# A change to a kernel

A Trainium2 kernel in raw Bass. Each change is traced through the code before it is run; then its result is given, and at the end why.

## The inputs

From the reference program:

~~~python
D_MODEL = 2048
BATCH = 1
SEQ = 256
DEPTH = 1
N_META = 16
RWKV_HEAD = 64
RWKV_HEADS = D_MODEL // RWKV_HEAD
RWKV_DIM = RWKV_HEADS * RWKV_HEAD
DECAY_LORA = 96
ICL_LORA = 96
GATE_LORA = 256
DECAY_SCALE = math.exp(-0.5)
GN_EPS = 64e-5
POOL_WINDOWS = (2, 4, 8, 16)
POOL_GROUPS = len(POOL_WINDOWS)
POOL_DIM = D_MODEL // 2
POOL_GROUP_DIM = POOL_DIM // POOL_GROUPS
N_BRANCHES = 2
RWKV_SPLITS = (RWKV_DIM, RWKV_DIM, RWKV_DIM, DECAY_LORA, ICL_LORA, GATE_LORA)
RWKV_COLS = sum(RWKV_SPLITS)
IN_COLS = RWKV_COLS + POOL_DIM + N_BRANCHES * D_MODEL
PEER_HEADS = 8
PEER_TOPK = 16
N_KEYS = 128
N_EXPERTS = N_KEYS * N_KEYS
PEER_KEY_DIM = 256
PEER_HALF = PEER_KEY_DIM // 2
PEER_BLOCK = 128
DN_ALPHA = (2.0 * DEPTH) ** 0.25
DN_BETA = (8.0 * DEPTH) ** -0.25
LN_EPS = 1e-5
kernel_name = 'hybrid_rwkv7_pool_peer_deepnorm'
_drawn_inputs = setup_inputs
def setup_inputs(seed: int = 0) -> dict:
    key = jax.random.key(seed)
    ks = iter(jax.random.split(key, 40))
    nrm = lambda shape, scale: jax.random.normal(next(ks), shape, jnp.float32) * scale
    uni = lambda shape, lo, hi: jax.random.uniform(next(ks), shape, jnp.float32, lo, hi)
    L, D = DEPTH, D_MODEL
    return {
        'x': nrm((BATCH, SEQ, D), 1.0),
        'meta_tokens': nrm((N_META, D), 1.0),
        'ln_in_g': 1.0 + nrm((D,), 0.05),
        'ln_in_b': nrm((D,), 0.05),
        'w_in': nrm((L, D, IN_COLS), D ** -0.5),
        'mu_shift': uni((L, RWKV_COLS), 0.0, 1.0),
        'w0': uni((L, RWKV_DIM), -4.0, 2.0),
        'w_w2': nrm((L, DECAY_LORA, RWKV_DIM), DECAY_LORA ** -0.5),
        'a0': nrm((L, RWKV_DIM), 0.5),
        'w_a2': nrm((L, ICL_LORA, RWKV_DIM), ICL_LORA ** -0.5),
        'w_g2': nrm((L, GATE_LORA, RWKV_DIM), GATE_LORA ** -0.5),
        'k_k': 0.85 + nrm((L, RWKV_DIM), 0.05),
        'k_a': 1.0 + nrm((L, RWKV_DIM), 0.05),
        'r_k': nrm((L, RWKV_HEADS, RWKV_HEAD), 0.1),
        'gn_g': 1.0 + nrm((L, RWKV_DIM), 0.05),
        'gn_b': nrm((L, RWKV_DIM), 0.05),
        'w_pool': nrm((L, POOL_GROUPS, POOL_GROUP_DIM, POOL_GROUP_DIM), POOL_GROUP_DIM ** -0.5),
        'pool_scale': 1.0 + nrm((L, POOL_DIM), 0.1),
        'b_gate': nrm((L, N_BRANCHES, D), 0.1),
        'w_branch_a': nrm((L, RWKV_DIM, D), RWKV_DIM ** -0.5),
        'w_branch_b': nrm((L, POOL_DIM, D), POOL_DIM ** -0.5),
        'w_out': nrm((L, D, D), DN_BETA * D ** -0.5),
        'ln1_g': 1.0 + nrm((L, D), 0.05),
        'ln1_b': nrm((L, D), 0.05),
        'w_q_peer': nrm((L, D, PEER_HEADS * PEER_KEY_DIM), D ** -0.5),
        'sub_keys': nrm((L, 2, N_KEYS, PEER_HALF), PEER_HALF ** -0.5),
        'u_table': nrm((L, N_EXPERTS, D), D ** -0.5),
        'v_table': nrm((L, N_EXPERTS, D), DN_BETA),
        'ln2_g': 1.0 + nrm((L, D), 0.05),
        'ln2_b': nrm((L, D), 0.05),
    }
def setup_inputs(seed=0):
    import zlib
    import numpy as np
    out = dict(_drawn_inputs(seed))
    spreads = {}
    factors = {}
    for name, (base, spread) in spreads.items():
        noise = np.random.default_rng([zlib.crc32(name.encode()), seed]).standard_normal(out[name].shape)
        drawn = base * np.exp(spread * noise) if base else spread * noise
        out[name] = __import__('jax').numpy.asarray(drawn.astype(out[name].dtype))
    for name, factor in factors.items():
        out[name] = (out[name] * factor).astype(out[name].dtype)
    return out
~~~

## The kernel

This version passes the check below. Parts that the changes do not touch are left out, as marked.

~~~python
import concourse.bass as bass
from concourse import mybir
from contextlib import ExitStack
import numpy as np
F32 = mybir.dt.float32
I32 = mybir.dt.int32
U32 = mybir.dt.uint32
F32R = mybir.dt.float32r
ALU = mybir.AluOpType
ACT = mybir.ActivationFunctionType
AX = mybir.AxisListType
P = 128
D = 2048
KT = D // P
META = 16
SEQ = 256
T = META + SEQ
TT = SEQ // P
HEAD = 64
PAIRS = D // P
CH = 64
NCH = 5
TP = NCH * CH
PAD = TP - T
DECAY_LORA = ICL_LORA = 96
GATE_LORA = 256
DECAY = float(np.exp(-0.5))
GN_EPS = 64e-5
LN_EPS = 1e-5
LORA0 = 3 * D
POOL0 = LORA0 + DECAY_LORA + ICL_LORA + GATE_LORA
# ... lines 32 to 41 left out
C_IOTA = C_LEV + 64 * (LEVELS - 1 + 1)
NCONST = C_IOTA + 16
# ... lines 44 to 61 left out
 V_OMR, V_OMK, V_OMV, V_W0H, V_A0H, V_KAH, V_KAC) = range(19)
NRAW, NVEC = 12, 19
class Core:
    def __init__(self, nc, ctx):
        self.nc, self.ctx, self.sems = nc, ctx, []
    def sem(self, name, kept=False):
        s = self.nc.alloc_semaphore(name)
        if not kept:
            self.sems.append(s)
        return s
# ... lines 72 to 75 left out
    def sb(self, name, shape, dt=F32, ctx=None, side="left"):
        return (ctx or self.ctx).enter_context(self.nc.sbuf_tensor(name, shape, dt, side=side))
    def ps(self, name, shape, ctx):
        return ctx.enter_context(self.nc.psum_tensor(name, shape, F32))
    def open_weights(self, w, ctx):
        half = [P, KT // 2, P]
        self.w_raw, self.w_high, self.w_rest = ([self.sb(f"{n}{i}", half, ctx=ctx) for i in range(3)] for n in ("w_half", "w_half_high", "w_half_rest"))
        self.s_raw = [self.sem(f"w_half{i}", kept=True) for i in range(3)]
        self.s_rounded, self.s_split, self.s_used = (self.sem(n, kept=True) for n in ("w_half_rounded", "w_half_split", "w_half_used"))
# ... lines 85 to 87 left out
        self.merge_at = len(self.halves)
# ... lines 89 to 91 left out
    def load_half(self, sp, g):
        src, h, c0 = self.halves[g]
        wait(sp, self.s_split, g - 2)
        sp.dma_start(self.w_raw[g % 3][:], src[:, h * KT // 2:(h + 1) * KT // 2, c0:c0 + P]).then_inc(self.s_raw[g % 3], 16)
    def round_half(self, act, g):
        wait(act, self.s_used, g - 2)
        act.wait_ge(self.s_raw[g % 3], 16 * (g // 3) + 16)
        self.nc.scalar.copy(self.w_high[g % 3][:].bitcast(F32R), self.w_raw[g % 3][:]).then_inc(self.s_rounded, 1)
    def rest_half(self, dve, g):
        dve.wait_ge(self.s_rounded, g + 1)
        rest_bits(self.nc.vector, self.w_rest[g % 3][:], self.w_raw[g % 3][:], self.w_high[g % 3][:]).then_inc(self.s_split, 1)
def wait(eng, sem, value):
    if not isinstance(value, int) or value > 0:
        eng.wait_ge(sem, value)
def leading_bits(nc, high, x):
    return nc.vector.tensor_copy(high.bitcast(F32R), x)
def rest_bits(eng, low, x, high):
    return eng.tensor_tensor(low.bitcast(F32R), x, high, ALU.subtract)
def split(nc, high, low, x):
    leading_bits(nc, high, x)
    nc.vector.drain()
    return rest_bits(nc.vector, low, x, high)
def product(nc, out, wts, x, start, stop):
    (wh, wl), (xh, xl) = wts, x
# ... lines 116 to 151 stand in the diff
            nc.gpsimd.memset(raw[:], 0.0).then_inc(s_zero, 1)
            nc.gpsimd.memset(k.mu_lora[:], 0.0).then_inc(s_zero, 1)
            pool.wait_ge(s_zero, 2)
            rows = [mu] + [w[n][0].rearrange("(r c) -> r c", c=P) for n in ("w0", "a0", "k_k", "k_a")]
            rows += [w["r_k"][0].rearrange("(r two) c -> r (two c)", two=2)]
            rows += [w[n][0].rearrange("(r c) -> r c", c=P) for n in ("gn_g", "gn_b")]
            rows += [w["b_gate"][0].rearrange("b (r c) -> (b r) c", c=P), w["pool_scale"][0].rearrange("(r c) -> r c", c=P)]
            at = 0
            for r in rows:
                done = 0
                while done < r.shape[0]:
# ... lines 163 to 279 stand in the diff
    ("r", 1), ("Z", 1), ("u", 1), ("lw", 0), ("sp", 3), ("f", 6), ("e", 0),
    ("s", 1), ("W", 1), ("r", 2), ("Z", 2), ("u", 2), ("la", 0), ("sp", 4), ("f", 6),
    ("s", 2), ("W", 2), ("r", 3), ("Z", 3), ("u", 3), ("lg", 0), ("sp", 5), ("f", 6),
    ("ex", 0), ("s", 3), ("W", 3), ("r", 4), ("Z", 4), ("u", 4), ("nm", 0), ("f", 6), ("e", 1),
    ("s", 4), ("W", 4), ("Z", 5), ("bo", 0), ("yc", 0), ("ahead", 0), ("f", 4),
# ... lines 285 to 290 left out
def rwkv_stage(k, w):
    nc = k.nc
    with ExitStack() as ctx:
        sb = lambda name, shape: k.sb(name, shape, ctx=ctx)
        two = lambda name, shape: [sb(f"{name}{i}", shape) for i in range(2)]
        three = lambda name, shape: [sb(f"{name}{i}", shape) for i in range(3)]
        HK = KT // 2
# ... lines 298 to 323 left out
        q = {n: k.sem(f"r_{n}") for n in names}
        n_zero = 9
        ones = k.const[:, C_ONES:C_ONES + P]
        turn = k.const[:, C_IST:C_IST + CH]
# ... lines 328 to 330 left out
        s_ps, y_ps = ch[1][:, 0:CH], ch[1][:, P:P + SEQ]
        def mask(c0, n):
            return k.const[:, c0:c0 + CH].rearrange("p (c t) -> p c t", c=1).to_broadcast((P, n, CH))
# ... lines 334 to 339 left out
        def chunks(i):
            return range(1 if (1 << i) >= META else 0, NCH)
# ... lines 342 to 345 left out
                    if name in units and 0 <= p < (PAIRS + 4 if name in STREAM else PAIRS):
                        units[name](i, p, p % 2)
        Wg = w["w_g2"][0].rearrange("(j p) c -> p j c", p=P)
        block = ctx.enter_context(nc.Block())
# ... lines 350 to 356 stand in the diff
                                 (wg2[:], Wg[:, :, b * P:(b + 1) * P])):
                    sp.dma_start(dst, src).then_inc(q["lora_w"], 16)
            for g in range(PAIRS * 6, k.merge_at + 3):
                k.load_half(sp, g)
        @block.gpsimd
        def _(pool):
            for t in (*r, *kx, *v, sg, am):
                nc.gpsimd.memset(t[:, 0:PAD], 0.0).then_inc(q["zero"], 1)
            nc.gpsimd.memset(eps[:], GN_EPS).then_inc(q["zero"], 1)
        @block.tensor
        def _(pe):
            at = [0]
            def f(n, b, par):
                for _ in range(n):
                    tile, kt = divmod(at[0], KT)
                    g, kh = divmod(at[0], HK)
                    if g == k.merge_at:
                        return
                    if kt == 0:
                        wait(pe, q["shifted"], tile - 1)
                    if kh == 0:
                        pe.wait_ge(k.s_split, g + 1)
# ... lines 379 to 383 left out
            def lw(_, p, par):
                wait(pe, q["lora_w"], p * 48 + 48)
                wait(pe, q["tok"], p * 2)
                wait(pe, q["bonr"], p)
                nc.tensor.matmul(low[:, 0:T], ww2[:], k.lora[0:DECAY_LORA, 0, :], start=True, stop=True).then_inc(q["lora_mm"], 1)
            def la(_, p, par):
                wait(pe, q["sig"], p * 3 + 1)
                nc.tensor.matmul(low[:, 0:T], wa2[:], k.lora[0:ICL_LORA, 1, :], start=True, stop=True).then_inc(q["lora_mm"], 1)
# ... lines 392 to 400 left out
            def bo(_, p, par):
                wait(pe, q["nroot"], p + 1)
                wait(pe, q["rk"], p + 1)
                nc.tensor.matmul(low[:, 0:SEQ], ones, rk[:, CH:TP], start=True, stop=True).then_inc(q["bonus"], 1)
# ... lines 405 to 488 left out
                wait(pe, q["sqr"], p + 1)
                nc.tensor.matmul(var_ps, ones, ysq[:], start=True, stop=True).then_inc(q["var"], 1)
            schedule({"f": f, "lw": lw, "la": la, "lg": lg, "nm": nm, "bo": bo, "gr": gr, "rb": rb, "rk": rk_, "t": t,
                      "Z": Z, "W": W_, "r": r_, "u": u_, "s": s_, "gm": gm, "gv": gv})
# ... lines 493 to 499 stand in the diff
                    return
                o = (V_OMR, V_OMK, V_OMV)[i]
                t = (r, kx, v)[i][par]
                if i == 0:
# ... lines 504 to 507 left out
                nc.scalar.activation(t[:, real], pr[(3 * p + i) % 2][:, 0:T], ACT.Copy, scale=cur[par][:, o:o + 1]).then_inc(q["own"], 1)
            def kn_(_, p, par):
                wait(act, q["shifted"], p * 3 + 3)
                wait(act, q["st"], p)
                nc.scalar.activation(kn[:], kx[par][:], ACT.Copy, scale=cur[par][:, V_KK:V_KK + 1])
                wait(act, q["norm"], p)
                nc.scalar.activation(sq[:], kx[par][:], ACT.Square, scale=cur[par][:, V_KK:V_KK + 1]).then_inc(q["ksq"], 1)
            def lw(_, p, par):
                wait(act, q["csum"], p)
                wait(act, q["lora_mm"], p * 3 + 1)
                nc.scalar.activation(sg[:, real], low[:, 0:T], ACT.Tanh, scale=0.5, bias=cur[par][:, V_W0H:V_W0H + 1]).then_inc(q["sig"], 1)
            def la(_, p, par):
                wait(act, q["st"], p)
                wait(act, q["lora_mm"], p * 3 + 2)
                nc.scalar.activation(am[:, real], low[:, 0:T], ACT.Tanh, scale=0.5, bias=cur[par][:, V_A0H:V_A0H + 1]).then_inc(q["sig"], 1)
            def lg(_, p, par):
                wait(act, q["done"], p - 2)
                wait(act, q["lora_mm"], p * 3 + 3)
                nc.scalar.copy(gate[p % 3][:], low[:, 0:SEQ]).then_inc(q["sig"], 1)
            def ex(_, p, par):
# ... lines 528 to 532 left out
                nc.scalar.activation(pm[:], csm[:], ACT.Exp, scale=-DECAY).then_inc(q["exps"], 1)
            def nm(_, p, par):
                wait(act, q["st"], p)
                wait(act, q["norm"], p + 1)
                nc.scalar.activation(rn[:], low[:, 0:TP], ACT.Sqrt).then_inc(q["nroot"], 1)
            def ab(_, p, par):
                wait(act, q["shifted"], p * 3 + 3)
                wait(act, q["tok"], p * 2)
                nc.scalar.copy(vst[:], c3(v[par][:])).then_inc(q["vst"], 1)
            def t(j, p, par):
                wait(act, q["tok_mm"], p * 2 + j + 1)
                n = min(8, 3 * NCH - 2 - 8 * j) * CH
                dst = tok[par][:].rearrange("p a b -> p (a b)")[:, 8 * j * CH:8 * j * CH + n]
                nc.scalar.copy(dst, low[:, 0:n]).then_inc(q["tok"], 1)
            def r_(c, p, par):
                wait(act, q["rhs"], p * 5 + c + 1)
                nc.scalar.copy(rhs[:], rhs_ps).then_inc(q["rhsc"], 1)
            def u_(c, p, par):
                wait(act, q["U"], p * 5 + c + 1)
                nc.scalar.copy(u[:], u_ps).then_inc(q["Uc"], 1)
            def y(_, p, par):
                wait(act, q["done"], p)
                wait(act, q["Yo"], p * 4 + 4)
                nc.scalar.copy(yc[:], y_ps).then_inc(q["Yc"], 1)
# ... lines 557 to 559 left out
            def gv(_, p, par):
                wait(act, q["done"], p)
                wait(act, q["var"], p + 1)
                nc.scalar.activation(rstd[:], var_ps, ACT.Sqrt, scale=1.0 / HEAD, bias=eps[:, 0:1]).then_inc(q["vsqrt"], 1)
            def ge(_, p, par):
                wait(act, q["y"], p + 1)
                nc.scalar.copy(k.ya_high[:, p, :].bitcast(F32R), yc[:]).then_inc(q["yhigh"], 1)
            wait(act, q["zero"], n_zero)
            schedule({"ahead": sp_, "sp": sp_, "e": e, "kn": kn_, "lw": lw, "la": la, "lg": lg, "ex": ex, "nm": nm, "ab": ab, "t": t, "r": r_, "u": u_,
                      "yc": y, "gm": gm, "gv": gv, "ge": ge})
        @block.vector
# ... lines 571 to 577 stand in the diff
                n.tensor_copy(cur[par][:], k.vec[:, :, p]).then_inc(q["rm"], 1)
            def e(i, p, par):
                tile = 3 * p + i
                if p >= PAIRS:
                    if tile < k.merge_at // 2:
                        dve.wait_ge(k.s_used, 2 * tile + 2)
                        n.tensor_copy(k.pool_in[:, tile - 3 * PAIRS, :], pr[tile % 2][:, 0:T]).then_inc(q["shifted"], 1)
                    return
                m = (V_MUR, V_MUK, V_MUV)[i]
                t = (r, kx, v)[i][par][:, PAD + 1:]
                wait(dve, q["own"], p * 3 + i + 1)
                n.scalar_tensor_tensor(out=t, in0=pr[tile % 2][:, 0:T - 1], scalar=cur[par][:, m:m + 1], in1=t,
                                       op0=ALU.mult, op1=ALU.add).then_inc(q["shifted"], 1)
            def la(_, p, par):
                wait(dve, q["sig"], p * 3 + 1)
                n.tensor_scalar(sg[:, real], sg[:, real], 0.5, 0.5, ALU.mult, ALU.add)
                d()
                n.tensor_tensor_scan(cs[:], k.const[:, C_SCAN:C_SCAN + TP], sg[:], 0.0, ALU.mult, ALU.add)
# ... lines 596 to 598 left out
                n.tensor_tensor(csm[:], cs[:], sg[:], ALU.subtract).then_inc(q["csum"], 1)
# ... lines 600 to 608 left out
            def bo(_, p, par):
                wait(dve, q["bonus"], p + 1)
                n.tensor_tensor(bon[p % 3][:], low[:, 0:SEQ], v[par][:, CH:TP], ALU.mult).then_inc(q["bonr"], 1)
# ... lines 612 to 641 left out
            def Z(i, p, par):
                wait(dve, q["Z"], p * 5 + i)
                c0 = chunks(i).start
                n.tensor_tensor(zs[:, c0:], c3(inv[0][:, c0 * CH:TP]), mask(C_LEV + CH * i, NCH - c0), ALU.mult).then_inc(q["Zst"], 1)
            def W_(i, p, par):
                c0 = chunks(i).start
                add = slice(c0 * CH, TP)
# ... lines 649 to 656 left out
            def s_(c, p, par):
                if c < NCH - 1:
# ... lines 659 to 661 left out
                    if c:
                        ins = n.scalar_tensor_tensor(out=new, in0=s_ps, scalar=end, in1=spc[:], op0=ALU.mult, op1=ALU.add)
                    else:
                        ins = n.tensor_scalar(new, s_ps, end, None, ALU.mult)
# ... lines 666 to 712 left out
def row_broadcast(v):
    return v.rearrange("(a d) -> a d", a=1).to_broadcast((P, D))
def merge_stage(k, w):
    nc = k.nc
    groups = len(POOL_WINDOWS)
    with ExitStack() as ctx:
        HK = KT // 2
# ... lines 720 to 722 left out
        ps = [[k.ps(f"merge_ps{i}{n}", [P, 512], ctx) for n in range(4)] for i in range(2)]
        wm, sums = k.pool_mix, k.pool_sums
        s_wm, s_pd, s_mix = k.sem("pool_wm"), k.sem("pool_d"), k.sem("pool_mixed")
# ... lines 726 to 728 left out
        block = ctx.enter_context(nc.Block())
# ... lines 730 to 732 left out
        def _(sp):
            for g in range(groups):
                sp.dma_start(wm[:, g, :, :], w["w_pool"][0, g].rearrange("(j p) d -> p j d", p=P)).then_inc(s_wm, 16)
            for g in range(first + 3, last):
                k.load_half(sp, g)
                if g == first + 12:
                    for i in range(2):
                        sp.dma_start(k.out_raw[i][:], w["w_out"][0].rearrange("(k p) c -> p k c", p=P)[:, 4 * i:4 * i + 4, 0:512]).then_inc(k.s_out_w[i], 16)
        @block.tensor
        def _(pe):
            def tile(m, n, xs):
                hs = [j for j, (o, _) in enumerate(parts) if o == n]
                for j in hs:
                    g = first + m * PARTS + j
                    pe.wait_ge(k.s_split, g + 1)
                    for kh in range(HK):
                        kt = parts[j][1] * HK + kh
# ... lines 750 to 752 left out
            def mix():
                pe.wait_ge(s_wm, 16 * groups)
                for g in range(groups):
                    pe.wait_ge(s_pd, g + 1)
                    for j in range(2):
                        for i in range(2):
                            mm = nc.tensor.matmul(mixed(2 * g + j), wm[:, g, i, j * P:(j + 1) * P], k.pool_in[:, 2 * g + i, META:T],
                                                  start=(i == 0), stop=(i == 1))
                        mm.then_inc(s_mix, 1)
# ... lines 762 to 775 left out
        def _(act):
            for m in range(KT):
                for j, (n, h) in enumerate(parts):
# ... lines 779 to 784 left out
                    if n < 2 and h == 1:
                        wait(act, s_done, m - 1)
                        act.wait_ge(k.s_used, g + 1)
                        nc.scalar.activation(gt[m % 2][:, n, :], ps[m % 2][n][:, 0:SEQ], ACT.Sigmoid,
                                             bias=k.vec[:, V_BG0 + n, m:m + 1]).then_inc(s_gate, 1)
                    if m == 0 and j == 3:
                        for y in range(2 * groups):
                            act.wait_ge(s_mix, y // 2 * 2 + 2)
                            nc.scalar.activation(k.ybT_high[:, y, :].bitcast(F32R), mixed(y), ACT.Copy,
                                                 scale=k.pool_scale[:, y:y + 1]).then_inc(s_yb_high, 1)
# ... lines 795 to 797 left out
        def _(dve):
            v = nc.vector
            def window(g):
                a = k.pool_in[:, 2 * g:2 * g + 2, :]
                x, size, c0, at = a, 1, 0, 0
                v.drain()
                while size < POOL_WINDOWS[g]:
# ... lines 805 to 807 left out
                    x, c0, size, at = y, c0 + size, 2 * size, 1 - at
# ... lines 809 to 838 left out
def out_stage(k, w):
    nc = k.nc
    NB = D // 512
    with ExitStack() as ctx:
        QK = KT // 4
        raw = k.out_raw
        wh, wt = ([k.sb(f"out_w{n}{i}", [P, QK, 512], ctx=ctx) for i in range(2)] for n in ("_high", "_rest"))
        gam, bet = (k.sb(f"ln1_{n}", [P, D], ctx=ctx)[:, :] for n in ("gamma", "beta"))
        stats, mv, rs = k.sb("ln1_stats", [P, TT, 4, 6], ctx=ctx), k.sb("ln1_mv", [P, TT, 2], ctx=ctx), k.sb("ln1_rs", [P, TT, 4], ctx=ctx)
        ps = [[k.ps(f"out_ps{i}{t}", [P, 512], ctx) for t in range(TT)] for i in range(2)]
        tp = [k.ps(f"out_turn{i}", [P, 512], ctx) for i in range(4)]
        s_w, s_gb = k.s_out_w, k.sem("out_gb")
        s_split, s_quarter = k.sem("out_split"), k.sem("out_quarter")
        s_mm = [k.sem("out_mm0"), k.sem("out_mm1")]
        s_ev = [k.sem("out_ev0"), k.sem("out_ev1")]
        s_var, s_rt, s_h, s_tp, s_tc = k.sem("ln1_var"), k.sem("ln1_root"), k.sem("ln1_h"), k.sem("ln1_turn"), k.sem("ln1_turned")
        W = w["w_out"][0].rearrange("(k p) c -> p k c", p=P)
        ident = k.const[:, C_ID:C_ID + P]
        block = ctx.enter_context(nc.Block())
        @block.sync
        def _(sp):
            for n in range(NB):
                for q4 in range(4):
                    if n == 0 and q4 < 2:
                        continue
                    wait(sp, s_split, 4 * n + q4 - 1)
                    sp.dma_start(raw[q4 % 2][:], W[:, q4 * QK:(q4 + 1) * QK, n * 512:(n + 1) * 512]).then_inc(s_w[q4 % 2], 16)
            sp.dma_start(gam, row_broadcast(w["ln1_g"][0])).then_inc(s_gb, 16)
            sp.dma_start(bet, row_broadcast(w["ln1_b"][0])).then_inc(s_gb, 16)
            for i in range(2):
                sp.wait_ge(s_split, 4 * NB - 1 + i)
                sp.dma_start(k.query_raw[i], w["w_q_peer"][0].rearrange("(k p) c -> p k c", p=P)[:, :, i * P:(i + 1) * P]).then_inc(k.s_query_w[i], 16)
        @block.tensor
        def _(pe):
            def step(m, first=False):
                for i in range(2):
                    if not first:
                        wait(pe, s_ev[i], m * TT)
                    for q4 in range(4):
                        wait(pe, s_split, m * 8 + 4 * i + q4 + 1)
                        for t in range(TT):
                            for kh in range(QK):
                                kt = q4 * QK + kh
# ... lines 882 to 928 left out
        def _(act):
            for t in range(TT):
                act.wait_ge(s_var, t + 1)
                nc.scalar.activation(rs[:, t, 2:3], rs[:, t, 1:2], ACT.Sqrt).then_inc(s_rt, 1)
            for t in range(TT):
                for q4 in range(4):
                    act.wait_ge(s_tp, t * 4 + q4 + 1)
                    nc.scalar.copy(k.h1T[:, 4 * q4:4 * q4 + 4, t * P:(t + 1) * P], tp[q4][:].rearrange("p (j t) -> p j t", t=P)).then_inc(s_tc, 1)
def route_peer_stage(k, w, out):
    nc = k.nc
    NEG = -3.0e38
# ... lines 940 to 946 left out
    with ExitStack() as ctx:
        sb = lambda name, shape, dt=F32: k.sb(name, shape, dt, ctx=ctx)
        wt = [k.query_raw, [sb(f"query_w1{i}", [P, KT, P]) for i in range(2)]]
# ... lines 950 to 965 left out
        gam, bet = sb("ln2_gamma", [P, D]), sb("ln2_beta", [P, D])
        y = sb("ln2_y", [P, D])
        stats, mv, rs = sb("ln2_stats", [P, 4, 6]), sb("ln2_mv", [P, 2]), sb("ln2_rs", [P, 4])
# ... lines 969 to 979 left out
        s_aid, s_gb, s_var, s_root, s_norm, s_out = k.sem("peer_aid"), k.sem("peer_gb"), k.sem("peer_var"), k.sem("peer_root"), k.sem("peer_norm"), k.sem("peer_out")
        W = w["w_q_peer"][0].rearrange("(k p) c -> p k c", p=P)
        ident = k.const[:, C_ID:C_ID + P]
# ... lines 983 to 990 left out
        block = ctx.enter_context(nc.Block())
        @block.sync
        def _(sp):
            sp.dma_start(keys[:], w["sub_keys"][0].rearrange("s k c -> k s c")).then_inc(s_key_in, 16)
            for h in range(1, HEADS):
                for i in range(2):
                    if h > 1:
                        sp.wait_ge(s_qmm, 2 * (h - 2) + i + 1)
                    col = (2 * h + i) * P
                    sp.dma_start(wt[h % 2][i][:], W[:, :, col:col + P]).then_inc(s_wq[h % 2][i], 16)
            sp.dma_start(gam[:], row_broadcast(w["ln2_g"][0])).then_inc(s_gb, 16)
            sp.dma_start(bet[:], row_broadcast(w["ln2_b"][0])).then_inc(s_gb, 16)
            for t in range(TT):
                for n in range(4):
                    sp.wait_ge(s_norm, 4 * t + n + 1)
                    sp.dma_start(out[0, t * P:(t + 1) * P, n * 512:(n + 1) * 512], y[:, n * 512:(n + 1) * 512]).then_inc(s_out, 16)
            sp.wait_ge(s_out, 16 * 4 * TT)
        @block.gpsimd
        def _(pool):
            for u in range(UNITS + 1):
                for i in range(UNIT):
                    if u < UNITS:
                        n = UNIT * u + i
                        t, h, j = place(n)
                        if t == 0 and j == 0:
                            pool.wait_ge(s_idx, h + 1)
                        if n >= RU:
                            pool.wait_ge(s_dot, n - RU + 1)
                        pool.indirect_dma_start(ur[n % RU][:], None, w["u_table"][0],
                                                bass.IndirectOffsetOnAxis(ap=k.idx[:, t, h, j:j + 1], axis=0)).then_inc(s_u[n % RU], 16)
                    for b in range(len(due(u))):
                        n = UNIT * due(u).start + len(due(u)) * i + b
                        t, h, j = place(n)
                        if n >= RV:
                            pool.wait_ge(s_added, n - RV + 1)
                        pool.indirect_dma_start(vr[n % RV][:], None, w["v_table"][0],
                                                bass.IndirectOffsetOnAxis(ap=k.idx[:, t, h, j:j + 1], axis=0)).then_inc(s_v[n % RV], 16)
        @block.tensor
        def _(pe):
# ... lines 1030 to 1033 left out
            def query(h, part, parts):
                for m in range(2 * KT * part // parts, 2 * KT * (part + 1) // parts):
                    i, kt = divmod(m, KT)
# ... lines 1037 to 1083 left out
        def _(act):
# ... lines 1085 to 1101 left out
            def root(t):
                act.wait_ge(s_var, t + 1)
                nc.scalar.activation(rs[:, 2:3], rs[:, 1:2], ACT.Sqrt).then_inc(s_root, 1)
# ... lines 1105 to 1135 left out
        def _(dve):
            v, d = nc.vector, nc.vector.drain
            v.tensor_scalar(aid[:], ident, ALPHA, None, ALU.mult).then_inc(s_aid, 1)
            def best16(value, index, values, left, where):
# ... lines 1140 to 1142 left out
                for o in where:
                    v.max_index(index(o)[:, 0:8], value(o)[:, 0:8], values(o))
                    ins = v.match_replace(left(o), value(o)[:, 0:8], values(o), NEG)
# ... lines 1146 to 1203 left out
            def finish(t):
# ... lines 1205 to 1210 left out
                norm_stats(nc, y[:, :], P, stats, mv, rs).then_inc(s_var, 1)
                dve.wait_ge(s_root, t + 1)
                dve.wait_ge(s_gb, 32)
                scale, p = rs[:, 2:3], rs[:, 3:4]
# ... lines 1215 to 1220 left out
                for n in range(4):
# ... lines 1222 to 1226 left out
                    v.tensor_tensor(y[:, c], y[:, c], bet[:, c], ALU.add).then_inc(s_norm, 1)
# ... lines 1228 to 1244 left out
def program(nc, w, out):
    ctx = ExitStack()
    with ctx:
        k = Core(nc, ctx)
        k.lora_tiles = ((LORA0, DECAY_LORA), (LORA0 + DECAY_LORA, ICL_LORA),
                        (POOL0 - GATE_LORA, P), (POOL0 - P, P))
        k.const = k.sb("constants", [P, NCONST])
        k.h = k.sb("h", [P, TT, D])
        k.vec = k.sb("vectors", [P, NVEC, PAIRS])
        k.pool_scale = k.sb("pool_scale_t", [P, POOL_DIM // P])
        k.mu_lora = k.sb("mu_lora", [P, 4])
        k.om_lora = k.sb("one_minus_mu_lora", [P, 4])
        k.idx = k.sb("experts", [P, TT, HEADS, TOPK], I32)
        k.gates = k.sb("gates", [P, TT, HEADS, TOPK])
        with ExitStack() as front:
# ... lines 1260 to 1271 stand in the diff
            k.release_sems()
            k.ybT = k.sb("ybT", [P, KT // 2, SEQ], ctx=front)
            k.ybT_high = k.sb("ybT_high", [P, KT // 2, SEQ], ctx=front)
            k.out_raw = [k.sb(f"out_w{i}", [P, 4, 512], side="right") for i in range(2)]
            merged = ExitStack()
            with ExitStack() as pool:
                k.pool_mix = k.sb("pool_mix", [P, len(POOL_WINDOWS), 2, 2 * P], ctx=pool, side="right")
                k.pool_sums = [k.sb(f"pool_sums{i}", [P, 2, T], ctx=pool, side="right") for i in range(2)]
            k.mT = k.sb("mergedT", [P, KT, SEQ], ctx=merged, side="right")
            k.mT_high = k.sb("mergedT_high", [P, KT, SEQ], ctx=merged, side="right")
            k.s_out_w = [k.sem(f"out_w{i}") for i in range(2)]
            k.query_raw = [x[:].rearrange("p a (b c) -> p (a b) c", c=P) for x in k.out_raw]
            k.s_query_w = [k.sem(f"query_w{i}") for i in range(2)]
            merge_stage(k, w)
        k.h1T = k.sb("h1T", [P, KT, SEQ])
# ... lines 1287 to 1289 left out
_INS = ["x", "meta_tokens", "ln_in_g", "ln_in_b", "w_in", "mu_shift", "w0", "w_w2", "a0", "w_a2", "w_g2", "k_k", "k_a", "r_k",
# ... lines 1291 to 1305 left out
~~~

## The check

Each version is built for the chip and then run in the instruction-level simulator with its race detector on. The run must end, and the outputs must be finite and agree with the reference within bounds. A version can fail by a data race, a semaphore race, a deadlock, NaN or inf, wrong values, a read of memory that it has not written, or a refusal by the build. The simulator fills memory that was never written with NaN and refuses most reads of bytes that still belong to an earlier tile.

## Change 1, to the kernel above

~~~diff
--- before.py
+++ after.py
@@ -116,36 +116,48 @@
     for n, (a, b) in enumerate(((wh, xh), (wh, xl), (wl, xh))):
         mm = nc.tensor.matmul(out, a.bitcast(F32R), b.bitcast(F32R), start=start and n == 0, stop=stop and n == 2)
     return mm
-def input_stage(k, w):
+def front_stage(k, w):
     nc = k.nc
     with ExitStack() as ctx:
-        xm = k.sb("x_meta", [META, D], ctx=ctx)
-        gam = k.sb("ln_in_gamma", [P, D], ctx=ctx)
-        bet = k.sb("ln_in_beta", [P, D], ctx=ctx)
-        raw = k.sb("raw_vectors", [P, 2, P], ctx=ctx)
-        stats = k.sb("ln_stats", [P, 3, 4, 6], ctx=ctx)
-        mv = k.sb("ln_mean_var", [P, 3, 2], ctx=ctx)
-        rs = k.sb("ln_rstd", [P, 3, 2], ctx=ctx)
-        tp = [k.ps(f"turn{i}", [P, 512], ctx) for i in range(4)]
-        pv = k.ps("turn_vectors", [P, 256], ctx)
-        s_zero, s_rest = k.sem("in_zero"), k.sem("in_rest")
-        s_x0, s_const, s_x, s_raw = k.sem("in_x0"), k.sem("in_const"), k.sem("in_x"), k.sem("in_raw")
-        s_gb, s_var, s_rstd, s_h = k.sem("in_gamma_beta"), k.sem("in_var"), k.sem("in_rstd"), k.sem("in_h")
-        s_turn, s_out, s_pv = k.sem("in_turned"), k.sem("in_evacuated"), k.sem("in_vectors_turned")
+        sb = lambda name, shape: k.sb(name, shape, ctx=ctx)
+        lraw, lhigh, lrest = (sb(f"lora_weights{n}", [P, KT, POOL0 - LORA0]) for n in ("", "_high", "_rest"))
+        turned = [sb(f"x_turned{i}", [P, KT, P]) for i in range(TT)]
+        meta_turned = sb("meta_turned", [P, KT, META])
+        raw, gb_raw, gb = sb("raw_vectors", [P, 2, P]), sb("ln_in_rows", [2 * KT, P]), sb("ln_in_vectors", [P, 2 * KT])
+        stats, mv, rs = sb("ln_stats", [P, 3, 4, 6]), sb("ln_mean_var", [P, 3, 2]), sb("ln_rstd", [P, 3, 2])
+        xm = turned[1][0:META].rearrange("p k t -> p (k t)")
+        gam, bet = (t[:].rearrange("p k t -> p (k t)") for t in turned)
+        tp = [k.ps(f"turn{i}", [P, 512], ctx) for i in range(3)]
+        pv = k.ps("turn_vectors", [P, 512], ctx)
+        pp = [k.ps(f"lora_project{i}", [P, T], ctx) for i in range(4)]
+        s_meta, s_x = k.sem("in_meta"), [k.sem("in_x0"), k.sem("in_x1")]
+        s_id, s_gb_raw, s_gb_turn, s_gb = k.sem("in_identity"), k.sem("in_ln_rows"), k.sem("in_ln_turned"), k.sem("in_ln_vectors")
+        s_const, s_zero, s_raw, s_pv, s_om = (k.sem(f"in_{n}") for n in ("const", "zero", "raw", "vectors_turned", "one_minus_mu"))
+        s_var, s_rstd, s_h = k.sem("in_var"), k.sem("in_rstd"), k.sem("in_h")
+        s_turn, s_meta_ev, s_ev, s_hT = k.sem("in_turned"), k.sem("in_meta_evacuated"), k.sem("in_evacuated"), k.sem("in_hT")
+        s_w, s_wround, s_wsplit = [k.sem(f"lora_w{g}") for g in range(4)], k.sem("lora_rounded"), k.sem("lora_split")
+        s_mm, s_own, s_mix, s_wide = k.sem("lora_projected"), k.sem("lora_own"), k.sem("lora_mixed"), k.sem("in_gamma_beta")
         ident = k.const[:, C_ID:C_ID + P]
-        tiles = [(xm[:, :], META, 0), (k.h[:, 0, :], P, META), (k.h[:, 1, :], P, META + P)]
+        tiles = [(xm, META), (k.h[:, 0, :], P), (k.h[:, 1, :], P)]
+        ORDER4 = (2, 3, 0, 1)
+        QK = KT // 4
         block = ctx.enter_context(nc.Block())
         @block.sync
         def _(sp):
-            sp.dma_start(k.h[:, 0, :], w["x"][0, 0:P, :]).then_inc(s_x0, 16)
-            sp.dma_start(k.h[:, 1, :], w["x"][0, P:SEQ, :]).then_inc(s_x, 16)
-            sp.dma_start(xm[:], w["meta_tokens"]).then_inc(s_x, 16)
-            sp.dma_start(gam[:], w["ln_in_g"].rearrange("(a d) -> a d", a=1).to_broadcast((P, D))).then_inc(s_gb, 16)
-            sp.dma_start(bet[:], w["ln_in_b"].rearrange("(a d) -> a d", a=1).to_broadcast((P, D))).then_inc(s_gb, 16)
-            sp.dma_start(k.const[:], w["consts"]).then_inc(s_const, 16)
+            for t in range(TT):
+                sp.dma_start(k.h[:, t, :], w["x"][0, t * P:(t + 1) * P, :]).then_inc(s_x[t], 16)
             src = w["w_in"][0].rearrange("(k p) c -> p k c", p=P)
             for g in range(4):
-                sp.dma_start(k.lora_raw[:, 4 * g:4 * g + 4, :], src[:, 4 * g:4 * g + 4, LORA0:POOL0]).then_inc(k.s_lora_w[g], 16)
+                sp.dma_start(lraw[:, QK * g:QK * g + QK, :], src[:, QK * g:QK * g + QK, LORA0:POOL0]).then_inc(s_w[g], 16)
+            for g in range(3):
+                k.load_half(sp, g)
+            sp.dma_start(k.const[:, P:NCONST], w["consts"][:, P:NCONST]).then_inc(s_const, 16)
+            for n, (dst, g) in enumerate(((gam, "ln_in_g"), (bet, "ln_in_b"))):
+                sp.wait_ge(s_hT, 4 * n + 5)
+                sp.dma_start(dst, row_broadcast(w[g])).then_inc(s_wide, 16)
+            for g in range(3, 6):
+                k.load_half(sp, g)
+            sp.wait_ge(s_const, 16)
         @block.gpsimd
         def _(pool):
             mu = w["mu_shift"][0, 0:3 * D].rearrange("(r c) -> r c", c=P)
@@ -163,117 +175,175 @@
                     n = min(r.shape[0] - done, P - at % P)
                     pool.dma_start(raw[at % P:at % P + n, at // P, :], r[done:done + n, :]).then_inc(s_raw, 16)
                     done, at = done + n, at + n
-            k.n_raw = at
             for i, (c0, n) in enumerate(k.lora_tiles):
                 pool.dma_start(k.mu_lora[0:n, i:i + 1], w["mu_shift"][0, c0:c0 + n].rearrange("(n a) -> n a", a=1)).then_inc(s_raw, 16)
         n_dma = 10 + len(k.lora_tiles)
+        @block.tensor
+        def _(pe):
+            pe.wait_ge(s_id, 16)
+            pe.wait_ge(s_gb_raw, 32)
+            nc.tensor.transpose(pv[:, 256:256 + 2 * KT], gb_raw[:], ident[0:2 * KT, 0:2 * KT]).then_inc(s_gb_turn, 1)
+            pe.wait_ge(s_h, 1)
+            for kt in range(KT):
+                mm = nc.tensor.transpose(tp[0][:, kt * META:(kt + 1) * META], xm[:, kt * P:(kt + 1) * P], ident[0:META, 0:META])
+            mm.then_inc(s_turn, 1)
+            for n in range(4 * TT):
+                t, q = divmod(n, 4)
+                pe.wait_ge(s_h, t + 2)
+                if n == 2:
+                    pe.wait_ge(s_meta_ev, 1)
+                if n > 2:
+                    pe.wait_ge(s_ev, n - 2)
+                for j in range(4):
+                    mm = nc.tensor.transpose(tp[(n + 1) % 3][:, j * P:(j + 1) * P], k.h[:, t, (4 * q + j) * P:(4 * q + j + 1) * P], ident)
+                mm.then_inc(s_turn, 1)
+            pe.wait_ge(s_raw, 16 * n_dma)
+            pe.wait_ge(s_gb, 1)
+            nc.tensor.transpose(pv[:, 0:P], raw[:, 0, :], ident)
+            nc.tensor.transpose(pv[:, P:2 * P], raw[:, 1, :], ident).then_inc(s_pv, 1)
+            def project(i, g):
+                c0, n = k.lora_tiles[i]
+                for kt in range(QK * g, QK * g + QK):
+                    mm = product(nc, pp[i][0:n, :], [x[:, kt, c0 - LORA0:c0 - LORA0 + n] for x in (lhigh, lrest)],
+                                 (k.hT_high[:, kt, :], k.hT[:, kt, :]), kt == 0, kt == KT - 1)
+                return mm
+            pe.wait_ge(s_hT, 1 + 4 * TT)
+            pe.wait_ge(s_wsplit, 1)
+            for i in ORDER4:
+                project(i, 0)
+            for i in ORDER4:
+                for g in range(1, 4):
+                    if i == ORDER4[0]:
+                        pe.wait_ge(s_wsplit, g + 1)
+                    mm = project(i, g)
+                mm.then_inc(s_mm, 1)
+        @block.scalar
+        def _(act):
+            act.dma_start(xm, w["meta_tokens"]).then_inc(s_meta, 16)
+            act.dma_start(k.const[:, 0:P], w["consts"][:, 0:P]).then_inc(s_id, 16)
+            for n, g in enumerate(("ln_in_g", "ln_in_b")):
+                act.dma_start(gb_raw[n * KT:(n + 1) * KT, :], w[g].rearrange("(r c) -> r c", c=P)).then_inc(s_gb_raw, 16)
+            def root(i):
+                n = tiles[i][1]
+                act.wait_ge(s_var, i + 1)
+                nc.scalar.activation(rs[0:n, i, 1:2], rs[0:n, i, 0:1], ACT.Sqrt).then_inc(s_rstd, 1)
+            root(0)
+            act.wait_ge(s_gb_turn, 1)
+            nc.scalar.copy(gb[:], pv[:, 256:256 + 2 * KT]).then_inc(s_gb, 1)
+            root(1)
+            act.wait_ge(s_gb, 1)
+            for n in range(4 * TT):
+                t, q = divmod(n, 4)
+                if n == 2:
+                    root(2)
+                act.wait_ge(s_turn, n + 2)
+                for j in range(4):
+                    kt = 4 * q + j
+                    ins = nc.scalar.activation(turned[t][:, kt, :], tp[(n + 1) % 3][:, j * P:(j + 1) * P], ACT.Identity,
+                                               scale=gb[:, kt:kt + 1], bias=gb[:, KT + kt:KT + kt + 1])
+                ins.then_inc(s_ev, 1)
+            for g in range(4):
+                act.wait_ge(s_w[g], 16)
+                nc.scalar.copy(lhigh[:, QK * g:QK * g + QK, :].bitcast(F32R), lraw[:, QK * g:QK * g + QK, :]).then_inc(s_wround, 1)
+            for g in range(3):
+                k.round_half(act, g)
+            def own(n):
+                i = ORDER4[n]
+                c = k.lora_tiles[i][1]
+                act.wait_ge(s_mm, n + 1)
+                nc.scalar.activation(k.lora[0:c, i, :], pp[i][0:c, :], ACT.Copy, scale=k.om_lora[0:c, i:i + 1]).then_inc(s_own, 1)
+            def curve(n, f):
+                i = ORDER4[n]
+                c = k.lora_tiles[i][1]
+                act.wait_ge(s_mix, n + 1)
+                nc.scalar.activation(k.lora[0:c, i, :], k.lora[0:c, i, :], f)
+            act.wait_ge(s_om, 1)
+            own(0)
+            own(1)
+            curve(0, ACT.Sigmoid)
+            curve(1, ACT.Sigmoid)
+            own(2)
+            curve(2, ACT.Tanh)
+            own(3)
         @block.vector
         def _(dve):
-            def rest_of_tile(i):
-                _, n, t0 = (tiles[1:] + tiles[:1])[i]
-                for q in range(4):
-                    g = 4 * i + q + 1
-                    dve.wait_ge(s_out, g)
-                    rest_bits(nc.vector, k.hT[:, 4 * q:4 * q + 4, t0:t0 + n], tp[q][:, 0:4 * n].rearrange("p (k t) -> p k t", k=4),
-                              k.hT_high[:, 4 * q:4 * q + 4, t0:t0 + n]).then_inc(s_rest, 1)
-            for i, (x, n, _) in enumerate(tiles[1:] + tiles[:1]):
-                if i < 2:
-                    dve.wait_ge((s_x0, s_x)[i], (16, 32)[i])
+            v, d = nc.vector, nc.vector.drain
+            def measure(i):
+                x, n = tiles[i]
                 for j in range(4):
-                    nc.vector.bn_stats(stats[0:n, i, j, :], x[:, 512 * j:512 * (j + 1)])
-                nc.vector.drain()
-                nc.vector.bn_aggr(mv[0:n, i, :], stats[0:n, i, :, :])
-                nc.vector.drain()
-                nc.vector.tensor_scalar(rs[0:n, i, 0:1], mv[0:n, i, 1:2], LN_EPS, None, ALU.add)
-                nc.vector.drain()
-                nc.vector.reciprocal(rs[0:n, i, 0:1], rs[0:n, i, 0:1]).then_inc(s_var, 1)
-            dve.wait_ge(s_gb, 32)
-            for i, (x, n, _) in enumerate(tiles[1:] + tiles[:1]):
-                if i:
-                    rest_of_tile(i - 1)
+                    v.bn_stats(stats[0:n, i, j, :], x[:, 512 * j:512 * (j + 1)])
+                d()
+                v.bn_aggr(mv[0:n, i, :], stats[0:n, i, :, :])
+                d()
+                v.tensor_scalar(rs[0:n, i, 0:1], mv[0:n, i, 1:2], LN_EPS, None, ALU.add)
+                d()
+                v.reciprocal(rs[0:n, i, 0:1], rs[0:n, i, 0:1]).then_inc(s_var, 1)
+            def centre(i):
+                x, n = tiles[i]
                 dve.wait_ge(s_rstd, i + 1)
-                nc.vector.tensor_scalar(x, x, mv[0:n, i, 0:1], rs[0:n, i, 1:2], ALU.subtract, ALU.mult)
-                nc.vector.drain()
-                nc.vector.tensor_tensor(x, x, gam[0:n, :], ALU.mult)
-                nc.vector.drain()
-                nc.vector.tensor_tensor(x, x, bet[0:n, :], ALU.add).then_inc(s_h, 1)
-            rest_of_tile(2)
+                v.tensor_scalar(x, x, mv[0:n, i, 0:1], rs[0:n, i, 1:2], ALU.subtract, ALU.mult).then_inc(s_h, 1)
+            def rounded(n):
+                t, q = divmod(n, 4)
+                own, at = slice(4 * q, 4 * q + 4), slice(META + t * P, META + (t + 1) * P)
+                dve.wait_ge(s_ev, n + 1)
+                v.tensor_copy(k.hT_high[:, own, at].bitcast(F32R), turned[t][:, own, :])
+                d()
+                rest_bits(v, k.hT[:, own, at], turned[t][:, own, :], k.hT_high[:, own, at]).then_inc(s_hT, 1)
+            dve.wait_ge(s_meta, 16)
+            measure(0)
+            dve.wait_ge(s_x[0], 16)
+            measure(1)
+            centre(0)
+            centre(1)
+            dve.wait_ge(s_x[1], 16)
+            measure(2)
+            dve.wait_ge(s_gb, 1)
+            dve.wait_ge(s_turn, 1)
+            wide = lambda c: gb[:, c * KT:(c + 1) * KT].rearrange("p (k a) -> p k a", a=1).to_broadcast((P, KT, META))
+            v.tensor_tensor(meta_turned[:], tp[0][:, 0:KT * META].rearrange("p (k t) -> p k t", t=META), wide(0), ALU.mult).then_inc(s_meta_ev, 1)
+            d()
+            v.tensor_tensor(meta_turned[:], meta_turned[:], wide(1), ALU.add)
+            centre(2)
+            d()
+            v.tensor_copy(k.hT_high[:, :, 0:META].bitcast(F32R), meta_turned[:])
+            d()
+            rest_bits(v, k.hT[:, :, 0:META], meta_turned[:], k.hT_high[:, :, 0:META]).then_inc(s_hT, 1)
+            for n in range(4 * TT):
+                rounded(n)
+            for g in range(4):
+                dve.wait_ge(s_wround, g + 1)
+                rest_bits(v, lrest[:, QK * g:QK * g + QK, :], lraw[:, QK * g:QK * g + QK, :], lhigh[:, QK * g:QK * g + QK, :]).then_inc(s_wsplit, 1)
             dve.wait_ge(s_pv, 1)
-            nc.vector.tensor_copy(k.vec[:, 0:8, :], pv[:, 0:P].rearrange("p (v r) -> p v r", r=16))
-            nc.vector.tensor_copy(k.vec[:, 8:NRAW, :], pv[:, P:P + 64].rearrange("p (v r) -> p v r", r=16))
-            nc.vector.tensor_copy(k.pool_scale[:], pv[:, P + 64:P + 72])
-            nc.vector.drain()
-            nc.vector.tensor_scalar(k.vec[:, V_OMR:V_OMV + 1, :], k.vec[:, V_MUR:V_MUV + 1, :], -1.0, 1.0, ALU.mult, ALU.add)
-            nc.vector.tensor_scalar(k.vec[:, V_W0H:V_A0H + 1, :], k.vec[:, V_W0:V_A0 + 1, :], 0.5, None, ALU.mult)
-            nc.vector.tensor_scalar(k.vec[:, V_KAH, :], k.vec[:, V_KA, :], 0.5, None, ALU.mult)
-            nc.vector.tensor_scalar(k.vec[:, V_KAC, :], k.vec[:, V_KA, :], -0.5, 1.0, ALU.mult, ALU.add)
-            nc.vector.tensor_scalar(k.om_lora[:], k.mu_lora[:], -1.0, 1.0, ALU.mult, ALU.add)
-        @block.scalar
-        def _(act):
-            for i, (_, n, _) in enumerate(tiles[1:] + tiles[:1]):
-                act.wait_ge(s_var, i + 1)
-                nc.scalar.activation(rs[0:n, i, 1:2], rs[0:n, i, 0:1], ACT.Sqrt).then_inc(s_rstd, 1)
-            g = 0
-            for i, (_, n, t0) in enumerate(tiles[1:] + tiles[:1]):
-                for q in range(4):
-                    g += 1
-                    act.wait_ge(s_turn, g)
-                    nc.scalar.copy(k.hT_high[:, 4 * q:4 * q + 4, t0:t0 + n].bitcast(F32R),
-                                   tp[(g - 1) % 4][:, 0:4 * n].rearrange("p (k t) -> p k t", k=4)).then_inc(s_out, 1)
-        @block.tensor
-        def _(pe):
-            pe.wait_ge(s_const, 16)
-            pe.wait_ge(s_raw, 16 * n_dma)
-            nc.tensor.transpose(pv[:, 0:P], raw[:, 0, :], ident)
-            nc.tensor.transpose(pv[:, P:2 * P], raw[:, 1, :], ident).then_inc(s_pv, 1)
-            g = 0
-            for i, (x, n, _) in enumerate(tiles[1:] + tiles[:1]):
-                pe.wait_ge(s_h, i + 1)
-                for q in range(4):
-                    g += 1
-                    if g > 4:
-                        pe.wait_ge(s_rest, g - 4)
-                    for j in range(4):
-                        mm = nc.tensor.transpose(tp[(g - 1) % 4][:, j * n:(j + 1) * n],
-                                                 x[:, (4 * q + j) * P:(4 * q + j + 1) * P], ident[0:n, 0:n])
-                    mm.then_inc(s_turn, 1)
-def lora_stage(k, w):
-    nc = k.nc
-    with ExitStack() as ctx:
-        raw = k.lora_raw
-        wh, wt = (k.sb(f"lora_weights{n}", [P, KT, POOL0 - LORA0], ctx=ctx) for n in ("_high", "_rest"))
-        pp = [k.ps(f"lora_project{i}", [P, T], ctx) for i in range(len(k.lora_tiles))]
-        s_w, s_split = k.s_lora_w, k.sem("lora_split")
-        s_mm, s_own, s_mix = k.sem("lora_projected"), k.sem("lora_own"), k.sem("lora_mixed")
-        block = ctx.enter_context(nc.Block())
-        @block.tensor
-        def _(pe):
-            for g in range(4):
-                pe.wait_ge(s_split, g + 1)
-                for i, (c0, n) in enumerate(k.lora_tiles):
-                    for kt in range(4 * g, 4 * g + 4):
-                        mm = product(nc, pp[i][0:n, :], [x[:, kt, c0 - LORA0:c0 - LORA0 + n] for x in (wh, wt)],
-                                     (k.hT_high[:, kt, :], k.hT[:, kt, :]), kt == 0, kt == KT - 1)
-                    if g == 3:
-                        mm.then_inc(s_mm, 1)
-        @block.vector
-        def _(dve):
-            for g in range(4):
-                dve.wait_ge(s_w[g], 16)
-                split(nc, *(x[:, 4 * g:4 * g + 4, :] for x in (wh, wt, raw))).then_inc(s_split, 1)
-            for i, (_, n) in enumerate(k.lora_tiles):
-                dve.wait_ge(s_own, i + 1)
-                nc.vector.scalar_tensor_tensor(out=k.lora[0:n, i, 1:T], in0=pp[i][0:n, 0:T - 1], scalar=k.mu_lora[0:n, i:i + 1],
-                                               in1=k.lora[0:n, i, 1:T], op0=ALU.mult, op1=ALU.add).then_inc(s_mix, 1)
-        @block.scalar
-        def _(act):
-            for i, (_, n) in enumerate(k.lora_tiles):
-                act.wait_ge(s_mm, i + 1)
-                nc.scalar.activation(k.lora[0:n, i, :], pp[i][0:n, :], ACT.Copy, scale=k.om_lora[0:n, i:i + 1]).then_inc(s_own, 1)
-            for i, f in ((0, ACT.Tanh), (2, ACT.Sigmoid), (3, ACT.Sigmoid)):
-                act.wait_ge(s_mix, i + 1)
-                n = k.lora_tiles[i][1]
-                nc.scalar.activation(k.lora[0:n, i, :], k.lora[0:n, i, :], f)
+            v.tensor_copy(k.vec[:, 0:8, :], pv[:, 0:P].rearrange("p (v r) -> p v r", r=16))
+            v.tensor_copy(k.vec[:, 8:NRAW, :], pv[:, P:P + 64].rearrange("p (v r) -> p v r", r=16))
+            v.tensor_copy(k.pool_scale[:], pv[:, P + 64:P + 72])
+            v.tensor_scalar(k.om_lora[:], k.mu_lora[:], -1.0, 1.0, ALU.mult, ALU.add).then_inc(s_om, 1)
+            d()
+            v.tensor_scalar(k.vec[:, V_OMR:V_OMV + 1, :], k.vec[:, V_MUR:V_MUV + 1, :], -1.0, 1.0, ALU.mult, ALU.add)
+            v.tensor_scalar(k.vec[:, V_W0H:V_A0H + 1, :], k.vec[:, V_W0:V_A0 + 1, :], 0.5, None, ALU.mult)
+            v.tensor_scalar(k.vec[:, V_KAH, :], k.vec[:, V_KA, :], 0.5, None, ALU.mult)
+            v.tensor_scalar(k.vec[:, V_KAC, :], k.vec[:, V_KA, :], -0.5, 1.0, ALU.mult, ALU.add)
+            for g in range(3):
+                k.rest_half(dve, g)
+            def mix(n):
+                i = ORDER4[n]
+                c = k.lora_tiles[i][1]
+                dve.wait_ge(s_own, n + 1)
+                v.scalar_tensor_tensor(out=k.lora[0:c, i, 1:T], in0=pp[i][0:c, 0:T - 1], scalar=k.mu_lora[0:c, i:i + 1],
+                                       in1=k.lora[0:c, i, 1:T], op0=ALU.mult, op1=ALU.add).then_inc(s_mix, 1)
+            def residual(g, op, t):
+                v.tensor_tensor(k.h[:, t, :], k.h[:, t, :], g, op)
+            dve.wait_ge(s_wide, 32)
+            dve.wait_ge(s_turn, 1 + 4 * TT)
+            residual(gam, ALU.mult, 0)
+            mix(0)
+            residual(gam, ALU.mult, 1)
+            mix(1)
+            d()
+            residual(bet, ALU.add, 0)
+            mix(2)
+            residual(bet, ALU.add, 1)
+            mix(3)
 ORDER = (
     ("sp", 1), ("cv", 0), ("gr", 0), ("r", 0), ("t", 0), ("sp", 2), ("f", 6),
     ("u", 0), ("rb", 0), ("s", 0), ("rk", 0), ("t", 1), ("kn", 0), ("f", 6),
@@ -350,7 +420,7 @@
         @block.sync
         def _(sp):
             for b in range(PAIRS):
-                for u in range(6):
+                for u in range(6 if b else 0):
                     k.load_half(sp, b * 6 + u)
                 wait(sp, q["lora_mm"], b * 3)
                 for dst, src in ((ww2[:], w["w_w2"][0][:, b * P:(b + 1) * P]), (wa2[:], w["w_a2"][0][:, b * P:(b + 1) * P]),
@@ -493,7 +563,7 @@
         @block.scalar
         def _(act):
             def sp_(u, b, par):
-                if b * 6 + u < k.merge_at + 3:
+                if 3 <= b * 6 + u < k.merge_at + 3:
                     k.round_half(act, b * 6 + u)
             def e(i, p, par):
                 if p >= PAIRS:
@@ -571,7 +641,7 @@
         def _(dve):
             d, n = nc.vector.drain, nc.vector
             def sp_(u, b, par):
-                if b * 6 + u < k.merge_at + 3:
+                if 3 <= b * 6 + u < k.merge_at + 3:
                     k.rest_half(dve, b * 6 + u)
             def cv(_, p, par):
                 d()
@@ -1260,12 +1330,8 @@
             k.hT = k.sb("hT", [P, KT, T], ctx=front)
             k.hT_high = k.sb("hT_high", [P, KT, T], ctx=front)
             k.lora = k.sb("lora", [P, 4, T], ctx=front)
-            with ExitStack() as early:
-                k.lora_raw = k.sb("lora_weights", [P, KT, POOL0 - LORA0], ctx=early)
-                k.s_lora_w = [k.sem(f"lora_w{g}") for g in range(4)]
-                input_stage(k, w)
-                lora_stage(k, w)
             k.open_weights(w, front)
+            front_stage(k, w)
             k.ya_high, k.ya_rest = (k.sb(f"yaT_{n}", [P, KT, SEQ], ctx=front) for n in ("high", "rest"))
             k.pool_in = k.sb("pool_in", [P, POOL_DIM // P, T], ctx=front)
             rwkv_stage(k, w)
~~~

### Trace

1. Hunks in order.
   - `input_stage` and `lora_stage` become one `front_stage`. New SBUF: `lraw/lhigh/lrest`, `turned[0..1]` (aliased by `xm`, `gam`, `bet`), `meta_turned`, `gb_raw`, `gb`. PSUM: 3 `tp`, 1 `pv`, 4 `pp`. About 29 semaphores.
   - Sync queue: x, LoRA weights, halves 0-2, constants from column P, `gam`/`bet`, halves 3-5.
   - PE, ACT and DVE bodies are rewritten, with tile order `ORDER4 = (2, 3, 0, 1)`.
   - rwkv sync skips `load_half` at b=0. ACT and DVE `sp_` skip g<3.
   - `program`: `open_weights` now comes before `front_stage`, and the `early` scope is gone.

2. SBUF, bytes per partition.
   - Lasting: h 16384, vec 1216, pool_scale 32, mu and om 32, idx and gates 2048, giving 19712.
   - hT pair 34816 and lora 4352 give 58880. Nine halves of 4096 give 95744.
   - LoRA weights are 3 x 28672 = 86016, giving 181760. `turned` 16384 gives 198144.
   - `meta_turned` 1024, `raw` 1024, `gb_raw` 512, `gb` 128, stats 288, mv and rs 48 give 201168, plus the constants.
   - NCONST is partly hidden. The Trainium skill's SBUF page gives about 208 KiB usable, so constants would need about 2,900 columns to overflow.
   - As a comparison, the unchanged merge stage holds at least 19712 + 39168 + 36864 + 32768 (ya) + 8704 (pool_in) + 16384 (ybT) + 16384 (out_raw) + 32768 (mT) = 202752 plus the same constants, already above 201168. Space closes.

3. PSUM: 3 + 1 + 4 = 8 tensors, each at most 2 KiB, in 8 banks. `pv` is 512 fp32, one bank. `pp` is 272 fp32 in four tensors as before; they fit the remaining four banks.

4. PE start. `pe.wait_ge(s_id, 16)` and `s_gb_raw` 32 cover both row DMAs in full. `gb_raw` [32,128] turns into `pv[:,256:288]` with a 32x32 identity. ACT copies it after `s_gb_turn`. Could PE later write `pv[:,0:256]` while ACT reads that bank? `pe.wait_ge(s_gb, 1)` closes this. The identity is loaded by `k.const[:, 0:P]`. The line defining C_ID is left out, so its being column 0 is not visible.

5. `tp` rotation, tile `(n + 1) % 3`. Meta uses tp[0]. n=0 uses tp[1], n=1 uses tp[2], both fresh. n=2 uses tp[0] after `s_meta_ev` 1, signalled by the DVE multiply that reads it. n=3 uses tp[1] after `s_ev` 1 (n=0 evacuated). n=5 uses tp[0] after `s_ev` 3 (n=2). n=7 uses tp[2] after `s_ev` 5 (n=4). Each reuse waits for exactly the previous reader.

6. Is there a cycle among ACT, DVE and PE?
   - DVE: measure 0, measure 1, centre 0 (`s_rstd` 1), centre 1 (2), measure 2, `s_gb`, `s_turn` 1, meta multiply, centre 2 (`s_rstd` 3).
   - ACT: root 0, gb copy (needs only PE's first transpose), root 1, n=0 (`s_turn` 2), n=1 (3), root 2 (`s_var` 3).
   - PE reaches `s_turn` 3 with `s_h` 2 only; its n=2 needs `s_meta_ev`, which DVE gives before centre 2.
   - root 2 therefore runs, then centre 2, and `s_h` 3 releases n=4. No cycle.

7. Alias `xm` in `turned[1]`. ACT first writes `turned[1]` at n=4 after `act.wait_ge(s_turn, 6)`. PE's meta transposes are earlier in its in-order completion stream, and DVE's accesses precede `s_h` 1. Ordered.

8. Aliases `gam` and `bet`. The sync waits are `s_hT` 5 and 9. The count is 1 for meta plus one per `rounded(n)`. At 5, rounded 0-3 have finished reading `turned[0]`; at 9, rounded 4-7 have finished `turned[1]`. ACT's writes are behind `s_ev`, which `rounded` waits on. DVE reads both only after `s_wide` 32, the full total of two DMAs.

9. Meta arithmetic on DVE: multiply, `d()`, add, centre 2, `d()`, rounded copy, `d()`, `rest_bits`. Could the copy read `meta_turned` stale? The drain after centre 2 closes it. `wide` broadcasts gb columns 0:16 and 16:32 over META, matching gamma and beta. `tp[0]` was laid out as kt*16, matching `"p (k t) -> p k t"`. There is one PSUM input, which is legal.

10. Normalised h. `centre` leaves (x-mean)*rstd in `k.h`; PE transposes it, and ACT applies gamma and beta per partition, since features are now partitions. The old removed multiply and add must still reach `k.h`. `residual(gam, ALU.mult, t)`, then `d()`, then `residual(bet, ALU.add, t)` do so. Could they overwrite h before PE reads it? `dve.wait_ge(s_turn, 1 + 4 * TT)` closes that. hT destinations are META + t*P, as before.

11. LoRA. ACT waits each `s_w[g]`, rounds, DVE waits `s_wround`, PE waits `s_wsplit`. The four g=0 groups open in four different banks. `s_mm` follows tiles 2,3,0,1, the same order as `own`. The tail: ACT own 0, own 1, curve 0 (`s_mix` 1), curve 1 (2), own 2, curve 2 (3), own 3. DVE mix 0,1,2,3 need `s_own` 1,2,3,4. mix 2 needs own 2, which needs mix 1; mix 3 needs own 3, which needs mix 2. It advances. Sigmoid lands on tiles 2 and 3, Tanh on 0, none on 1, as before.

12. Vectors. `mu_lora` DMAs count in `s_raw` 16*14, through PE and `s_pv` to DVE. `om_lora` is signalled by `s_om` before ACT uses it. The `k.vec` derivations follow a drain, so they read settled rows.

13. Halves. `load_half` 0-2 have no wait. `load_half` 3 waits `s_split` 1, after `rest_half(0)`, so `w_raw[0]` is free and `s_raw[0]` 16 has already been consumed before it rises to 32. Loads 4 and 5 wait 2 and 3, both produced before DVE waits `s_wide`, while sync has issued gam and bet first. No cycle. These DMAs may outlast the block. Does anything miss them? `round_half(3)` waits `s_raw[0]` 32 on a kept semaphore, and the buffers live in `front`. rwkv resumes loads at g=6 with `s_split` 4, and the skips of g<3 match the three already split; `round_half(3)` waits `s_used` 1 from PE's g=0.

14. Remaining DMAs. Constants from P on are waited by the final `sp.wait_ge(s_const, 16)`; x, meta, rows, weights and gam/bet all have consumers that wait. `k.n_raw` is dropped; no printed line reads it. The extra 8 semaphores stay small against the 256 on the core, of which some are reserved, though the full rwkv list is left out.

15. Weighing: no fault was found. The riskiest accesses are the gamma and beta DMAs over `turned`, closed by `sp.wait_ge(s_hT, 4 * n + 5)`, and the in-place h update closed by the `s_turn` 9 wait. Residual risk is the hidden C_ID offset and unprinted users of removed names. The forecast is that the version passes.

Verdict before the run: it passes the check (chance of passing: 84 in 100).

### Result

The version passed the check. It also gave the right result on a Trainium2 chip.

## Why change 1 passed

A near version failed with a data race:

~~~text
RaceCondition: Single-core race (core 0)
READ(h) without proper synchronization with prior op WRITE(h) which is DVE instruction #60, but this READ is only synchronized with DVE instructions through #52.
Prior Instruction I-553 : DVE TensorTensor wait:S[in_turned]>=9 out=[dt.float32@h_set:[[4096, 128], [1, 2048]]] in=[dt.float32@h_set:[[4096, 128], [1, 2048]], dt.float32@x_turned0_set:[[2048, 128], [1, 2048]]] op=AluOpType.mult 
Current Instruction I-559 : DVE TensorTensor out=[dt.float32@h_set:[[4096, 128], [1, 2048]]] in=[dt.float32@h_set:[[4096, 128], [1, 2048]], dt.float32@x_turned1_set:[[2048, 128], [1, 2048]]] op=AluOpType.add 
~~~

From that version to this one:

~~~diff
--- before.py
+++ after.py
@@ -340,4 +340,5 @@
             residual(gam, ALU.mult, 1)
             mix(1)
+            d()
             residual(bet, ALU.add, 0)
             mix(2)
~~~

The easiest place to break is the residual update moved to the end of the DVE body. The old multiply by gamma and add of beta now run in place on `k.h`, interleaved with the mixes. `residual(bet, ALU.add, 0)` reads the rows that `residual(gam, ALU.mult, 0)` wrote. The operations between them do not order that pair: `mix(0)` and `mix(1)` wait on `s_own`, which ACT raises after its own reads of the projections, and neither `residual` call increments anything. Only the `d()` after `mix(1)` makes the DVE writes complete first.

The near version lacks exactly that line. Its message names the pair: I-553, the multiply carrying `S[in_turned]>=9` with `x_turned0_set` (gamma), and I-559, the add with `x_turned1_set` (beta), synchronised with DVE only through #52 while the write is #60.

The deciding rule comes from the message: program order on DVE does not order a read after a write. The Trainium skill's Vector engine page agrees: the per-op pipeline flush does not make a same-engine read-after-write safe. It measured that hazard between consecutive ops, and says that one intervening DVE op removed it. Here other DVE operations intervene, so the page's measurement does not show that the near version would go wrong on a chip; no such run is given.

The trace in hindsight. The forecast was right. Step 10 decided it: it placed `d()` between the gamma multiply and the beta add, and closed the earlier PE reads with `1 + 4 * TT`, which is 9. It did not ask what the interleaved mixes order, and step 15 counted the in-place h update among the riskiest accesses but named only the `s_turn` 9 wait, not the drain, as what closes it. Step 4 rested on the left-out line for `C_ID`, steps 2 and 14 on the hidden constants and rwkv lists; the pass settles the identity offset, the space and semaphore totals, and the absence of users of the removed names.

To carry over. When a change turns an adjacent DVE chain into in-place passes interleaved with other DVE work, check each read-after-write pair for a drain or a wait that covers the producer; waits on another engine's unrelated progress do not supply one.
